# A change to a kernel

A Trainium2 kernel in Tile. Each change is traced through the code before it is run; then its result is given, and at the end why.

## The inputs

From the reference program:

~~~python
D_MODEL = 1024
BATCH = 1
SEQ = 1024
DEPTH = 2
N_MIXERS = 2
N_ATTN_LAYERS = (DEPTH + N_MIXERS - 1) // N_MIXERS
N_GMLP_LAYERS = DEPTH // N_MIXERS
HEAD_DIM = 64
N_HEADS = D_MODEL // HEAD_DIM
N_KV_HEADS = N_HEADS // 4
KV_GROUP = N_HEADS // N_KV_HEADS
Q_WIDTH = N_HEADS * HEAD_DIM
KV_WIDTH = N_KV_HEADS * HEAD_DIM
QKV_WIDTH = Q_WIDTH + 2 * KV_WIDTH
Q_BLOCK = 128
ROPE_THETA = 10000.0
ROPE_PAIRS_AXIS = HEAD_DIM // 4
GRID_W = 64
GMLP_FFN = 6 * D_MODEL
GMLP_HALF = GMLP_FFN // 2
GMLP_CHUNK = 128
GMLP_GROUPS = 16
GMLP_GROUP_WIDTH = GMLP_HALF // GMLP_GROUPS
MLP_HIDDEN = 4 * D_MODEL
N_MOD = 6
EPS = 1e-6
kernel_name = "hybrid_gqa_gmlp_adaln_encoder"
_drawn_inputs = setup_inputs
def setup_inputs(seed: int = 0) -> dict:
    key = jax.random.key(seed)
    ks = jax.random.split(key, 20)
    def nrm(k, shape, scale):
        return jax.random.normal(k, shape, jnp.float32) * scale
    return {
        "x": nrm(ks[0], (BATCH, SEQ, D_MODEL), 1.0),
        "c": nrm(ks[1], (BATCH, D_MODEL), 1.0),
        "ada_w": nrm(ks[2], (DEPTH, D_MODEL, N_MOD * D_MODEL), 0.5 * D_MODEL ** -0.5),
        "ada_b": nrm(ks[3], (DEPTH, N_MOD * D_MODEL), 0.01),
        "norm1_g": 1.0 + nrm(ks[4], (DEPTH, D_MODEL), 0.05),
        "norm2_g": 1.0 + nrm(ks[5], (DEPTH, D_MODEL), 0.05),
        "attn_w_qkv": nrm(ks[6], (N_ATTN_LAYERS, D_MODEL, QKV_WIDTH), D_MODEL ** -0.5),
        "attn_q_norm_g": 1.0 + nrm(ks[7], (N_ATTN_LAYERS, HEAD_DIM), 0.05),
        "attn_k_norm_g": 1.0 + nrm(ks[8], (N_ATTN_LAYERS, HEAD_DIM), 0.05),
        "attn_w_o": nrm(ks[9], (N_ATTN_LAYERS, Q_WIDTH, D_MODEL), Q_WIDTH ** -0.5),
        "gmlp_w_in": nrm(ks[10], (N_GMLP_LAYERS, D_MODEL, GMLP_FFN), D_MODEL ** -0.5),
        "gmlp_b_in": nrm(ks[11], (N_GMLP_LAYERS, GMLP_FFN), 0.01),
        "gmlp_ln_g": 1.0 + nrm(ks[12], (N_GMLP_LAYERS, GMLP_HALF), 0.05),
        "gmlp_ln_b": nrm(ks[13], (N_GMLP_LAYERS, GMLP_HALF), 0.01),
        "gmlp_w_s": nrm(ks[14], (N_GMLP_LAYERS, GMLP_GROUPS, GMLP_CHUNK, GMLP_CHUNK), GMLP_CHUNK ** -0.5),
        "gmlp_b_s": 1.0 + nrm(ks[15], (N_GMLP_LAYERS, GMLP_GROUPS, GMLP_CHUNK), 0.05),
        "gmlp_w_out": nrm(ks[16], (N_GMLP_LAYERS, GMLP_HALF, D_MODEL), GMLP_HALF ** -0.5),
        "mlp_w_in": nrm(ks[17], (DEPTH, D_MODEL, MLP_HIDDEN), D_MODEL ** -0.5),
        "mlp_w_out": nrm(ks[18], (DEPTH, MLP_HIDDEN, D_MODEL), MLP_HIDDEN ** -0.5),
    }
def setup_inputs(seed=0):
    import zlib
    import numpy as np
    out = dict(_drawn_inputs(seed))
    spreads = {}
    factors = {'norm1_g': 3.169,
     'attn_q_norm_g': 8.0,
     'attn_k_norm_g': 8.0,
     'gmlp_b_in': 8.0,
     'gmlp_ln_g': 5.684,
     'gmlp_ln_b': 48.039,
     'gmlp_b_s': 5.513}
    for name, (base, spread) in spreads.items():
        noise = np.random.default_rng([zlib.crc32(name.encode()), seed]).standard_normal(out[name].shape)
        drawn = base * np.exp(spread * noise) if base else spread * noise
        out[name] = __import__('jax').numpy.asarray(drawn.astype(out[name].dtype))
    for name, factor in factors.items():
        out[name] = (out[name] * factor).astype(out[name].dtype)
    return out
~~~

## The kernel

This version passes the check below.

~~~python
import math
from contextlib import ExitStack
import numpy as np
import concourse.bass as bass
import concourse.tile as tile
from concourse import mybir
from concourse._compat import with_exitstack
from concourse.masks import make_identity
F32 = mybir.dt.float32
F32R = mybir.dt.float32r
AF = mybir.ActivationFunctionType
ALU = mybir.AluOpType
AX = mybir.AxisListType
PSUM = bass.MemoryType.PSUM
P = 128
D = 1024
KT = 8
SEQ = 1024
HALF = 512
NH = 16
NKV = 4
HD = 64
EPS = 1e-6
CB = 512
INS = (
    "xT", "cond", "ada", "ada_b", "ng", "wqkv", "qkg", "wo", "wu", "wv", "bu", "bv",
    "lng", "lnb", "ws", "bs", "wgo", "wi", "wm", "rope", "sel",
)
@with_exitstack
def encoder_kernel(ctx: ExitStack, tc: tile.TileContext, t: dict, out: bass.AP):
    nc = tc.nc
    V, S, G, T = nc.vector, nc.scalar, nc.gpsimd, nc.tensor
    const = ctx.enter_context(tc.tile_pool(name="const", bufs=1))
    wpool = ctx.enter_context(tc.tile_pool(name="wpool", bufs=3))
    small = ctx.enter_context(tc.tile_pool(name="small", bufs=4))
    arena = ctx.enter_context(tc.tile_pool(name="arena", bufs=ARENA))
    uid = [0]
    def nm(s):
        uid[0] += 1
        return f"{s}_{uid[0]}"
    def pin(ins):
        tc.keep_in_program_order(ins)
    def slot(dt=F32, shape=(P, 512)):
        return arena.tile(list(shape), dt, tag="g", name=nm("g"))
    def f32(ap):
        return ap.bitcast(F32)
    ident = const.tile([P, P], F32, name="ident")
    make_identity(nc, ident)
    identr = const.tile([P, P], F32R, name="identr")
    V.tensor_copy(identr, ident)
    ones = const.tile([P, P], F32, name="ones")
    V.memset(ones, 1.0)
    epst = const.tile([P, 1], F32, name="epst")
    V.memset(epst, EPS)
    def load_w(src, shape, eng_hi, eng_lo, rpool=None):
        raw = (rpool or wpool).tile([P] + list(shape), F32, tag="wr", name=nm("wr"), bufs=None if rpool else RAW)
        nc.sync.dma_start(raw, src)
        hi = wpool.tile([P] + list(shape), F32R, tag="wh", name=nm("wh"))
        lo = wpool.tile([P] + list(shape), F32R, tag="wl", name=nm("wl"))
        if eng_hi is S:
            S.copy(hi, raw)
        else:
            eng_hi.tensor_copy(hi, raw)
        eng_lo.tensor_tensor(lo, raw, f32(hi), ALU.subtract)
        return hi, lo
    mod = const.tile([P, 2, 6, KT], F32, name="mod")
    adab = const.tile([P, 2, 6, KT], F32, name="adab")
    ng = const.tile([P, 2, 2, KT], F32, name="ng")
    amod = const.tile([P, 2, 2, KT], F32, name="amod")
    condb = const.tile([P, D], F32, name="condb")
    def mod_load(layer, j, k, rpool=None, pool_eng=False):
        raw = (rpool or wpool).tile([P, D], F32, tag="wr", name=nm("ada"), bufs=None if rpool else RAW)
        ld = nc.sync.dma_start(raw, t["ada"][layer, j * KT + k])
        if not rpool:
            pin(ld)
        acc = mod[:, layer, j, k : k + 1]
        if pool_eng:
            G.tensor_tensor(raw, raw, condb, ALU.mult)
            S.activation(raw, raw, AF.Identity, accum_out=acc)
            S.activation(acc, acc, AF.Identity, bias=adab[:, layer, j, k : k + 1])
        else:
            ins = V.scalar_tensor_tensor(raw, raw, 1.0, condb, ALU.mult, ALU.mult, accum_out=acc)
            if not rpool:
                pin(ins)
            V.tensor_tensor(acc, acc, adab[:, layer, j, k : k + 1], ALU.add)
    def mod_scale(layer, which, k):
        V.scalar_tensor_tensor(amod[:, layer, which, k : k + 1], mod[:, layer, 3 * which + 1, k : k + 1],
                               1.0, ng[:, layer, which, k : k + 1], ALU.add, ALU.mult)
    pending = [(0, j, k) for j in (2, 4, 3, 5) for k in range(KT)]
    pending += [(1, j, k) for j in (1, 0, 2, 4, 3, 5) for k in range(KT)]
    def mods(n, rpool=None):
        for _ in range(min(n, len(pending))):
            layer, j, k = pending.pop(0)
            mod_load(layer, j, k, rpool)
            if j in (1, 4):
                mod_scale(layer, j // 3, k)
    def rsqrt_small(ms, n):
        sd = small.tile([P, n], F32, tag="sd", name=nm("sd"))
        S.activation(sd, ms, AF.Sqrt)
        y = small.tile([P, n], F32, tag="y", name=nm("y"))
        V.reciprocal(y, sd)
        e = small.tile([P, n], F32, tag="e", name=nm("e"))
        V.tensor_tensor(e, y, y, ALU.mult)
        V.tensor_tensor(e, e, ms, ALU.mult)
        V.tensor_scalar(e, e, -0.5, 1.5, ALU.mult, ALU.add)
        r = small.tile([P, n], F32, tag="r", name=nm("r"))
        V.tensor_tensor(r, y, e, ALU.mult)
        return r
    def sq_sum(xt):
        acc = None
        for k in range(KT):
            sq = slot()
            S.activation(sq, xt[k], AF.Square)
            if acc is None:
                acc = sq
            else:
                V.tensor_tensor(acc, acc, sq, ALU.add)
        return acc
    def norm_rstd(acc, pp):
        ps = pp.tile([P, 4], F32, tag="mm", name=nm("ss"))
        for j in range(4):
            T.matmul(ps[:, j : j + 1], acc[:, j * P : (j + 1) * P], ones[:, 0:1], start=True, stop=True)
        ms = small.tile([P, 4], F32, tag="ms", name=nm("ms"))
        V.tensor_scalar(ms, ps, 1.0 / D, EPS, ALU.mult, ALU.add)
        r = rsqrt_small(ms, 4)
        dg = slot()
        for j in range(4):
            V.tensor_scalar_mul(dg[:, j * P : (j + 1) * P], ident, r[:, j : j + 1])
        ps = pp.tile([P, HALF], F32, tag="mm", name=nm("rb"))
        T.matmul(ps, ones, dg, start=True, stop=True)
        rb = slot()
        S.copy(rb, ps)
        return rb
    def norm_u(xk, layer, which, k, rb):
        u = slot()
        V.scalar_tensor_tensor(u, xk, amod[:, layer, which, k : k + 1], rb, ALU.mult, ALU.mult)
        return u
    def norm_hl(u, layer, which, k):
        sh = mod[:, layer, 3 * which, k : k + 1]
        hi = slot(F32R)
        S.activation(hi, u, AF.Identity, bias=sh)
        lo = slot(F32R)
        V.scalar_tensor_tensor(lo, u, sh, f32(hi), ALU.add, ALU.subtract)
        return hi, lo
    def norm(xt, layer, which, pp, acc=None):
        rb = norm_rstd(acc or sq_sum(xt), pp)
        us, hs = [], []
        for k in range(KT + 1):
            if k < KT:
                us.append(norm_u(xt[k], layer, which, k, rb))
            if k:
                hs.append(norm_hl(us[k - 1], layer, which, k - 1))
        return hs
    def load_x(hf):
        xs = []
        for k in range(KT):
            x_ = slot()
            nc.sync.dma_start(x_, t["xT"][k * P : (k + 1) * P, hf * HALF : (hf + 1) * HALF])
            xs.append(x_)
        return xs
    rowsum = const.tile([P, 8, NH], F32, name="rowsum")
    with ExitStack() as es:
        pp = es.enter_context(tc.tile_pool(name="ppq", bufs=8, space=PSUM))
        qraw = es.enter_context(tc.tile_pool(name="qraw", bufs=RAWQ))
        qn = {}
        kst = {}
        vt = {}
        def heads(ap, n):
            return ap[:, : n * HD].rearrange("p (h d) -> p h d", d=HD)
        def qk_rope(src, nh, i, tt):
            n = nh * HD
            dst, t2 = slot(), slot()
            ca = rt[i][0][:, tt * HD : (tt + 1) * HD].unsqueeze(1).broadcast_to([P, nh, HD])
            V.tensor_tensor(heads(dst, nh), heads(src, nh), ca, ALU.mult)
            xv, tv = heads(src, nh), heads(t2, nh)
            for a, b in ((0, 32), (32, 0)):
                sb = rt[i][1][:, tt * HD + a : tt * HD + a + 32].unsqueeze(1).broadcast_to([P, nh, 32])
                V.tensor_tensor(tv[:, :, a : a + 32], xv[:, :, b : b + 32], sb, ALU.mult)
            G.tensor_tensor(dst[:, :n], dst[:, :n], t2[:, :n], ALU.add)
            return dst
        def qkv_release(hf, cb, pss):
            n = 256 if cb == 0 else 512
            raws = []
            for j in range(4):
                raw = slot()
                S.copy(raw[:, :n], pss[j][:, :n])
                raws.append(raw)
                if cb == 0:
                    v_ = slot(F32R)
                    vv = v_.rearrange("p (g s d) -> p g s d", g=NKV, s=2)
                    pv = pss[j][:, 256:].rearrange("p (g d) -> p g d", g=NKV)
                    S.copy(vv[:, :, 0], pv)
                    V.tensor_tensor(vv[:, :, 1], pv, f32(vv[:, :, 0]), ALU.subtract)
                    vt[hf * 4 + j] = v_
            return raws
        def qkv_evac(hf, cb, raws):
            nh, i = (NKV, 1) if cb == 0 else (8, 0)
            n = nh * HD
            ss = small.tile([P, 4, nh], F32, tag="qss", name=nm("qss"))
            for j in range(4):
                sq = slot()
                S.activation(sq[:, :n], raws[j][:, :n], AF.Square)
                V.tensor_reduce(ss[:, j], heads(sq, nh), AX.X, ALU.add)
            ms = ss.rearrange("p a b -> p (a b)")
            V.tensor_scalar(ms, ms, 1.0 / HD, EPS, ALU.mult, ALU.add)
            r = rsqrt_small(ms, 4 * nh)
            kk = []
            def finish(j):
                dst = qk_rope(raws[j], nh, i, hf * 4 + j)
                G.tensor_tensor(heads(dst, nh), heads(dst, nh),
                                r[:, j * nh : (j + 1) * nh].unsqueeze(2).broadcast_to([P, nh, HD]), ALU.mult)
                return dst
            for j in range(4):
                if cb:
                    if hf and cb == 2:
                        deferred.append(lambda j=j: qn.update({(4 + j, 1): finish(j)}))
                    else:
                        qn[(hf * 4 + j, cb - 1)] = finish(j)
                    continue
                dst = finish(j)
                kh, kl = slot(F32R), slot(F32R)
                src = heads(dst, NKV).unsqueeze(2).broadcast_to([P, NKV, 2, HD])
                hv = kh.rearrange("p (g s d) -> p g s d", g=NKV, s=2)
                S.copy(hv, src)
                V.tensor_tensor(kl.rearrange("p (g s d) -> p g s d", g=NKV, s=2), src, f32(hv), ALU.subtract)
                kk.append((kh, kl))
            if cb == 0:
                kstacks(hf, kk)
        def kstacks(hf, kk):
            for g in range(NKV):
                for s in range(2):
                    pt = pp.tile([P, 512], F32R, tag="mm", name=nm("kt"))
                    for j in range(4):
                        T.transpose(pt[:, j * P : (j + 1) * P], kk[j][s][:, g * P : (g + 1) * P], identr)
                    d_ = slot(F32R)
                    S.copy(d_, f32(pt))
                    kst[(g, hf, s)] = d_
        def qkv_mm(hf, cbs, get_h):
            ps = {cb: [pp.tile([P, 512], F32, tag="mm", name=nm("qkv")) for j in range(4)] for cb in cbs}
            for kp in range(4):
                hp = get_h(kp)
                for cb in cbs:
                    wh, wl = load_w(t["wqkv"][cb, kp], (2, CB), S, G, qraw)
                    for i in range(2):
                        k = 2 * kp + i
                        for j in range(4):
                            p_ = ps[cb][j]
                            hh = hp[i][0][:, j * P : (j + 1) * P]
                            hl = hp[i][1][:, j * P : (j + 1) * P]
                            T.matmul(p_, hh, wh[:, i], start=k == 0, stop=False)
                            T.matmul(p_, hh, wl[:, i], start=False, stop=False)
                            T.matmul(p_, hl, wh[:, i], start=False, stop=k == KT - 1)
            return [ps[cb] for cb in cbs]
        deferred = []
        xs = load_x(0)
        nc.sync.dma_start(condb, t["cond"].broadcast_to([P, D]))
        acc0 = sq_sum(xs)
        S.activation(condb, condb, AF.Silu)
        for l in range(2):
            nc.sync.dma_start(adab[:, l], t["ada_b"][l])
            nc.sync.dma_start(ng[:, l], t["ng"][l])
        rb = norm_rstd(acc0, pp)
        hs = []
        xs1 = []
        def first_h(kp):
            us = []
            for k in (2 * kp, 2 * kp + 1):
                mod_load(0, 1, k, qraw)
                mod_scale(0, 0, k)
                mod_load(0, 0, k, qraw, True)
            for k in (2 * kp, 2 * kp + 1):
                us.append(norm_u(xs[k], 0, 0, k, rb))
            for i in range(2):
                hs.append(norm_hl(us[i], 0, 0, 2 * kp + i))
            if kp == 2:
                xs1.extend(load_x(1))
            return hs[2 * kp : 2 * kp + 2]
        pk, pq = qkv_mm(0, (0, 1), first_h)
        acc1 = sq_sum(xs1)
        rk = qkv_release(0, 0, pk)
        cs = [slot(), slot()]
        nc.sync.dma_start(cs[0], t["rope"][0])
        nc.sync.dma_start(cs[1], t["rope"][1])
        gb = slot()
        for i in range(2):
            for s in range(2):
                nc.sync.dma_start(gb[:, (2 * i + s) * HD : (2 * i + s + 1) * HD],
                                  t["qkg"][i, s : s + 1].broadcast_to([P, HD]))
        rt = []
        for i in range(2):
            row = []
            for s in range(2):
                r_ = slot()
                g_ = gb[:, (2 * i + s) * HD : (2 * i + s + 1) * HD]
                V.scalar_tensor_tensor(
                    r_.rearrange("p (a d) -> p a d", d=HD),
                    cs[s].rearrange("p (a d) -> p a d", d=HD),
                    0.125 if i == 0 else 1.0,
                    g_.unsqueeze(1).broadcast_to([P, 8, HD]), ALU.mult, ALU.mult)
                row.append(r_)
            rt.append(row)
        hs1 = norm(xs1, 0, 0, pp, acc1)
        rq = qkv_release(0, 1, pq)
        (ps,) = qkv_mm(0, (2,), lambda kp: hs[2 * kp : 2 * kp + 2])
        qkv_evac(0, 0, rk)
        qkv_evac(0, 1, rq)
        rq = qkv_release(0, 2, ps)
        (ps,) = qkv_mm(1, (0,), lambda kp: hs1[2 * kp : 2 * kp + 2])
        qkv_evac(0, 2, rq)
        rk = qkv_release(1, 0, ps)
        (ps,) = qkv_mm(1, (1,), lambda kp: hs1[2 * kp : 2 * kp + 2])
        qkv_evac(1, 0, rk)
        rq = qkv_release(1, 1, ps)
        (ps,) = qkv_mm(1, (2,), lambda kp: hs1[2 * kp : 2 * kp + 2])
        qkv_evac(1, 1, rq)
        rq = qkv_release(1, 2, ps)
        qkv_evac(1, 2, rq)
        del hs, hs1, xs, xs1, rb, ps, pk, pq, rk, rq, acc1
    ot = {}
    with ExitStack() as es:
        ppool = es.enter_context(tc.tile_pool(name="ppool", bufs=PBUFS))
        ps_s = es.enter_context(tc.tile_pool(name="ps_s", bufs=2, space=PSUM))
        ps_t = es.enter_context(tc.tile_pool(name="ps_t", bufs=TB, space=PSUM))
        ps_o = es.enter_context(tc.tile_pool(name="ps_o", bufs=OB, space=PSUM))
        def q_stage(qq, g):
            qh = []
            for j in range(2):
                q_ = qn[(2 * qq + j, g // 2)]
                src = q_[:, (g % 2) * 256 : (g % 2) * 256 + 256].rearrange("p (h d) -> p h d", h=4)
                d_ = slot(F32R)
                dv = d_.rearrange("p (h s d) -> p h s d", h=4, s=2)
                V.tensor_copy(dv[:, :, 0], src)
                V.tensor_tensor(dv[:, :, 1], src, f32(dv[:, :, 0]), ALU.subtract)
                qh.append(d_)
            return qh
        def q_trans(qh):
            qst = []
            for hp in range(2):
                pt = ps_t.tile([P, 512], F32R, tag="t", name=nm("qt"))
                for h in range(2):
                    for j in range(2):
                        pin(T.transpose(pt[:, (2 * h + j) * P : (2 * h + j + 1) * P],
                                        qh[j][:, (2 * hp + h) * P : (2 * hp + h + 1) * P], identr))
                d_ = slot(F32R)
                S.copy(d_, f32(pt))
                qst.append(d_)
            return qst
        class Unit:
            pass
        def s_stage(u, j):
            ps = ps_s.tile([P, SEQ], F32, tag="s", name=nm("s"))
            lhs = u.qst[u.h4 // 2][:, ((u.h4 % 2) * 2 + j) * P : ((u.h4 % 2) * 2 + j + 1) * P]
            for sh in range(2):
                for s in range(2):
                    pin(T.matmul(ps[:, sh * 512 : (sh + 1) * 512], lhs, kst[(u.g, sh, s)],
                                 start=s == 0, stop=s == 1))
            mx = small.tile([P, 1], F32, tag="mx", name=nm("mx"))
            pin(V.tensor_reduce(mx, ps, AX.X, ALU.max, negate=True))
            u.s.append((ps, mx))
        def e_stage(u, j):
            ps, mx = u.s[j]
            p_ = ppool.tile([P, SEQ], F32, tag="p", name=nm("p"))
            pin(S.activation(p_, ps, AF.Exp, bias=mx,
                             accum_out=rowsum[:, 2 * u.qq + j, u.head : u.head + 1]))
            u.p.append(p_)
        def t_stage(u, sp):
            pt = ps_t.tile([P, 512], F32, tag="t", name=nm("t"))
            for s in range(2):
                for j in range(2):
                    pin(T.transpose(pt[:, (2 * s + j) * P : (2 * s + j + 1) * P],
                                    u.p[j][:, (2 * sp + s) * P : (2 * sp + s + 1) * P], ident))
            pf = slot()
            pin(S.copy(pf, pt))
            u.t.append(pf)
        def h_stage(u, sp):
            pf = u.t[sp]
            hi, lo = slot(F32R), slot(F32R)
            pin(V.tensor_copy(hi, pf))
            e = V if sp in DVE_LO else G
            pin(e.tensor_tensor(lo, pf, f32(hi), ALU.subtract))
            u.pt.append((hi, lo))
        def v_stage(u, sp):
            if sp == 0:
                u.po = ps_o.tile([P, 256], F32, tag="o", name=nm("o"))
            hi, lo = u.pt[sp]
            for s in range(2):
                st = 2 * sp + s
                for part, src in ((0, hi), (1, lo)):
                    pin(T.matmul(u.po, vt[st][:, u.g * P : (u.g + 1) * P], src[:, s * 256 : (s + 1) * 256],
                                 start=st == 0 and part == 0, stop=st == 7 and part == 1))
            if sp < 3:
                return
            dt, hf = u.head // 2, u.qq // 2
            if (dt, hf) not in ot:
                ot[(dt, hf)] = slot()
            a = (u.head % 2) * 64
            b = 64 - a
            dst = ot[(dt, hf)][a : a + 64, (u.qq % 2) * 256 : (u.qq % 2) * 256 + 256]
            pin(S.copy(dst, u.po[b : b + 64]))
            u.fin = (dst, u.po[a : a + 64])
        def f_stage(u, _):
            dst, src = u.fin
            pin(V.tensor_tensor(dst, src, dst, ALU.add))
        stages = dict(s=s_stage, e=e_stage, t=t_stage, h=h_stage, v=v_stage, f=f_stage)
        units = []
        for qq in range(4):
            for g in range(NKV):
                for h4 in range(4):
                    u = Unit()
                    u.qq, u.g, u.h4, u.head = qq, g, h4, 4 * g + h4
                    u.s, u.p, u.t, u.pt = [], [], [], []
                    units.append(u)
        nu = len(units)
        nxt = q_trans(q_stage(0, 0))
        for i in range(nu + 2):
            u0 = units[i] if i < nu else None
            u1 = units[i - 1] if 0 < i <= nu else None
            u2 = units[i - 2] if i > 1 else None
            if u0:
                if i % 4 == 0:
                    qst = nxt
                u0.qst = qst
            for op in ORDER.split():
                f, w, j = op[0], int(op[1]), int(op[2])
                u = (u0, u1, u2)[w]
                if u:
                    stages[f](u, j)
            if i % 4 == 1 and i + 3 < nu:
                qh = q_stage(units[i + 3].qq, units[i + 3].g)
            if i % 4 == 2 and i + 2 < nu:
                nxt = q_trans(qh)
            if deferred:
                deferred.pop(0)()
            elif i % 2:
                mods(1)
        del qn, kst, vt
    pp = ctx.enter_context(tc.tile_pool(name="pp", bufs=8, space=PSUM))
    adar = ctx.enter_context(tc.tile_pool(name="adar", bufs=2))
    x = [None, None]
    def bank(s="mm"):
        return pp.tile([P, 512], F32, tag="mm", name=nm(s))
    sel = [slot(F32R, (32, 512)), slot(F32R, (32, 512))]
    for i in range(2):
        raw = slot(F32, (32, 512))
        nc.sync.dma_start(raw, t["sel"][:, i * 512 : (i + 1) * 512])
        V.tensor_copy(sel[i], raw)
    def wo_half(hf):
        ri = small.tile([P, 4, NH], F32, tag="ri", name=nm("ri"), bufs=1)
        V.reciprocal(ri, rowsum[:, 4 * hf : 4 * hf + 4])
        rs = small.tile([P, 4, 2, NH], F32R, tag="rs", name=nm("rs"), bufs=1)
        V.tensor_copy(rs[:, :, 0], ri)
        V.tensor_tensor(rs[:, :, 1], ri, f32(rs[:, :, 0]), ALU.subtract)
        pt = pp.tile([32, 512], F32R, tag="mm", name=nm("rt"))
        for j in range(4):
            T.transpose(pt[:, j * P : (j + 1) * P], rs[:, j].rearrange("p s h -> p (s h)"), identr)
        rT = slot(F32R, (32, 512))
        S.copy(rT, f32(pt))
        on = []
        for dt in range(8):
            pb = bank("bc")
            T.matmul(pb, sel[dt // 4][:, (dt % 4) * P : (dt % 4 + 1) * P], rT, start=True, stop=True)
            o_ = ot[(dt, hf)]
            V.tensor_tensor(o_, o_, pb, ALU.mult)
            hi, lo = slot(F32R), slot(F32R)
            S.copy(hi, o_)
            V.tensor_tensor(lo, o_, f32(hi), ALU.subtract)
            on.append((hi, lo))
        xs = load_x(hf)
        for m in range(KT):
            wh, wl = load_w(t["wo"][m], (KT, P), S, G)
            ps = bank("wo")
            for k in range(KT):
                T.matmul(ps, wh[:, k], on[k][0], start=k == 0, stop=False)
                T.matmul(ps, wh[:, k], on[k][1], start=False, stop=False)
                T.matmul(ps, wl[:, k], on[k][0], start=False, stop=k == KT - 1)
            V.scalar_tensor_tensor(xs[m], ps, mod[:, 0, 2, m : m + 1], xs[m], ALU.mult, ALU.add)
        x[hf] = xs
    def mlp_evac(ps):
        r = slot()
        S.activation(r, ps, AF.Relu)
        hi, lo = slot(F32R), slot(F32R)
        S.activation(hi, r, AF.Square)
        V.tensor_tensor(r, r, r, ALU.mult)
        V.tensor_tensor(lo, r, f32(hi), ALU.subtract)
        return hi, lo
    def mlp_in(layer, m, hs, hid, halves):
        mods(2, adar)
        wh, wl = load_w(t["wi"][layer, m], (KT, P), S, G)
        ps = {hf: bank("in") for hf in halves}
        for k in range(KT):
            for hf in halves:
                T.matmul(ps[hf], wh[:, k], hs[hf][k][0], start=k == 0, stop=False)
                T.matmul(ps[hf], wh[:, k], hs[hf][k][1], start=False, stop=False)
            for hf in halves:
                T.matmul(ps[hf], wl[:, k], hs[hf][k][0], start=False, stop=k == KT - 1)
        for hf in halves:
            hid[(m, hf)] = mlp_evac(ps[hf])
    def out_block(wsrc, g, hid, b, halves, done=None):
        for mp in range(4):
            wh, wl = load_w(wsrc[b, mp], (2, 4, P), S, G)
            for i in range(2):
                m = 2 * mp + i
                ps = {hf: bank("out") for hf in halves}
                for kt in range(4):
                    for hf in halves:
                        hi, lo = hid[(4 * b + kt, hf)]
                        T.matmul(ps[hf], wh[:, i, kt], hi, start=kt == 0, stop=False)
                        T.matmul(ps[hf], wh[:, i, kt], lo, start=False, stop=False)
                    for hf in halves:
                        hi, lo = hid[(4 * b + kt, hf)]
                        T.matmul(ps[hf], wl[:, i, kt], hi, start=False, stop=kt == 3)
                for hf in halves:
                    V.scalar_tensor_tensor(x[hf][m], ps[hf], g[:, m : m + 1], x[hf][m], ALU.mult, ALU.add)
                    if done:
                        done(hf, m)
    def mlp(layer, hA, normB, tail, done=None):
        hs = {0: hA}
        hid = {}
        for m in range(4):
            mlp_in(layer, m, hs, hid, (0,))
        hs[1] = normB()
        for m in range(4):
            mlp_in(layer, m, hs, hid, (1,))
        for b in range(1, 8):
            mlp_in(layer, 4 * b, hs, hid, (0, 1))
            out_block(t["wm"][layer], mod[:, layer, 5], hid, b - 1, (0, 1))
            for m in range(4 * b + 1, 4 * b + 4):
                mlp_in(layer, m, hs, hid, (0, 1))
        out_block(t["wm"][layer], mod[:, layer, 5], hid, 7, (0,), done)
        r = tail()
        out_block(t["wm"][layer], mod[:, layer, 5], hid, 7, (1,), done)
        return r
    wo_half(0)
    hA = norm(x[0], 0, 1, pp)
    wo_half(1)
    bu = const.tile([P, 24], F32, name="bu")
    lng = const.tile([P, 24], F32, name="lng")
    lnb = const.tile([P, 24], F32, name="lnb")
    nc.sync.dma_start(bu, t["bu"])
    nc.sync.dma_start(lng, t["lng"])
    nc.sync.dma_start(lnb, t["lnb"])
    def mlp0_tail():
        return norm(x[0], 1, 0, pp)
    def mlp0_normB():
        return norm(x[1], 0, 1, pp)
    hA = mlp(0, hA, mlp0_normB, mlp0_tail)
    pieces = {}
    for ct in range(24):
        i, r = divmod(ct, 3)
        if r == 0:
            pieces[ct] = ((2 * i, 0, P),)
        elif r == 1:
            pieces[ct] = ((2 * i, 0, 64), (2 * i + 1, 64, 64))
        else:
            pieces[ct] = ((2 * i + 1, 0, P),)
    ws = []
    bt = [slot() for _ in range(6)]
    def gmlp_consts():
        for i in range(4):
            w_ = slot()
            nc.sync.dma_start(w_, t["ws"][:, i * 512 : (i + 1) * 512])
            ws.append(w_)
        for i in range(4):
            ps = bank("rs")
            T.matmul(ps, ones, ws[i], start=True, stop=True)
            bb = slot()
            nc.sync.dma_start(bb, t["bs"][:, i * 512 : (i + 1) * 512].broadcast_to([P, 512]))
            for ct in range(24):
                for g, a, n in pieces[ct]:
                    if g // 4 == i:
                        V.scalar_tensor_tensor(
                            bt[ct // 4][a : a + n, (ct % 4) * P : (ct % 4 + 1) * P],
                            ps[a : a + n, (g % 4) * P : (g % 4 + 1) * P], lnb[a : a + n, ct : ct + 1],
                            bb[a : a + n, (g % 4) * P : (g % 4 + 1) * P], ALU.mult, ALU.add)
    def gmlp_half(hf, hs):
        st = small.tile([P, 4, 6, 6], F32, tag="st", name=nm("st"), bufs=2)
        vs = []
        for cb in range(6):
            ps = [bank("v") for _ in range(4)]
            bvt = slot()
            nc.sync.dma_start(bvt, t["bv"][:, cb * CB : (cb + 1) * CB].broadcast_to([P, CB]))
            for kp in range(4):
                wh, wl = load_w(t["wv"][cb, kp], (2, CB), S, G)
                for i in range(2):
                    k = 2 * kp + i
                    for j in range(4):
                        hh = hs[k][0][:, j * P : (j + 1) * P]
                        hl = hs[k][1][:, j * P : (j + 1) * P]
                        T.matmul(ps[j], hh, wh[:, i], start=k == 0, stop=False)
                        T.matmul(ps[j], hh, wl[:, i], start=False, stop=False)
                        T.matmul(ps[j], hl, wh[:, i], start=False, stop=k == KT - 1)
            row = []
            for j in range(4):
                v_ = slot()
                V.tensor_tensor(v_, ps[j], bvt, ALU.add)
                S.activation(v_, v_, AF.Gelu)
                V.bn_stats(st[:, j, cb], v_)
                row.append(v_)
            vs.append(row)
        mv = small.tile([P, 4, 2], F32, tag="mv", name=nm("mv"), bufs=2)
        for j in range(4):
            V.bn_aggr(mv[:, j], st[:, j].rearrange("p a b -> p (a b)"))
        ms = small.tile([P, 4], F32, tag="ms", name=nm("ms"))
        V.tensor_scalar(ms, mv[:, :, 1], EPS, None, ALU.add)
        r = rsqrt_small(ms, 4)
        nmr = small.tile([P, 4], F32, tag="nmr", name=nm("nmr"))
        V.scalar_tensor_tensor(nmr, mv[:, :, 0], -1.0, r, ALU.mult, ALU.mult)
        for cb in range(6):
            for j in range(4):
                V.tensor_scalar(vs[cb][j], vs[cb][j], r[:, j : j + 1], nmr[:, j : j + 1], ALU.mult, ALU.add)
        us = {}
        uv = {}
        def u_block(b):
            for ct in range(4 * b, 4 * b + 4):
                wh, wl = load_w(t["wu"][ct], (KT, P), S, G)
                ps = bank("u")
                for k in range(KT):
                    T.matmul(ps, wh[:, k], hs[k][0], start=k == 0, stop=False)
                    T.matmul(ps, wh[:, k], hs[k][1], start=False, stop=False)
                    T.matmul(ps, wl[:, k], hs[k][0], start=False, stop=k == KT - 1)
                u_ = slot()
                S.activation(u_, ps, AF.Gelu, bias=bu[:, ct : ct + 1])
                us[ct] = u_
        def mix_block(b):
            for ct in range(4 * b, 4 * b + 4):
                ps = bank("mix")
                c0 = (ct % 4) * P
                for j in range(4):
                    for g, a, n in pieces[ct]:
                        T.matmul(ps[a : a + n, j * P : (j + 1) * P], vs[b][j][:, c0 + a : c0 + a + n],
                                 ws[g // 4][:, (g % 4) * P : (g % 4 + 1) * P], start=True, stop=True)
                w_ = slot()
                V.scalar_tensor_tensor(
                    w_.rearrange("p (n q) -> p n q", n=4), ps.rearrange("p (n q) -> p n q", n=4),
                    lng[:, ct : ct + 1],
                    bt[ct // 4][:, c0 : c0 + P].unsqueeze(1).broadcast_to([P, 4, P]), ALU.mult, ALU.add)
                V.tensor_tensor(w_, w_, us.pop(ct), ALU.mult)
                hi, lo = slot(F32R), slot(F32R)
                S.copy(hi, w_)
                V.tensor_tensor(lo, w_, f32(hi), ALU.subtract)
                uv[(ct, hf)] = (hi, lo)
        u_block(0)
        for b in range(6):
            mix_block(b)
            if b < 5:
                u_block(b + 1)
            out_block(t["wgo"], mod[:, 1, 2], uv, b, (hf,))
    gmlp_consts()
    gmlp_half(0, hA)
    hB = norm(x[1], 1, 0, pp)
    gmlp_half(1, hB)
    hA = norm(x[0], 1, 1, pp)
    def store(hf, m):
        nc.sync.dma_start(out[m * P : (m + 1) * P, hf * HALF : (hf + 1) * HALF], x[hf][m])
    mlp(1, hA, lambda: norm(x[1], 1, 1, pp), lambda: None, store)
ARENA = 73
PBUFS = 4
RAW = 2
RAWQ = 4
DVE_LO = ()
TB = 3
OB = 1
ORDER = "s00 t10 t11 h10 e00 s01 h11 v20 v21 t12 e01 v22 v23 h12 t13 f20 h13"
def _pack(inp):
    a = {k: np.ascontiguousarray(v) for k, v in inp.items()}
    t = {}
    t["xT"] = a["x"][0].T
    t["cond"] = a["c"]
    t["ada"] = a["ada_w"].transpose(0, 2, 1).reshape(2, 48, P, D)
    t["ada_b"] = a["ada_b"].reshape(2, 6, KT, P).transpose(0, 3, 1, 2)
    t["ng"] = np.stack([a["norm1_g"], a["norm2_g"]], 1).reshape(2, 2, KT, P).transpose(0, 3, 1, 2)
    perm = np.concatenate([np.arange(0, HD, 2), np.arange(1, HD, 2)])
    hp = (np.arange(20)[:, None] * HD + perm[None]).reshape(-1)
    w = a["attn_w_qkv"][0]
    wq, wk, wv = w[:, hp[:1024]], w[:, hp[1024:1280]], w[:, 1280:]
    w = np.concatenate([wk, wv, wq], 1)
    t["wqkv"] = w.reshape(4, 2, P, 3, CB).transpose(3, 0, 2, 1, 4)
    sw = np.concatenate([perm[32:], perm[:32]])
    gq, gk = a["attn_q_norm_g"][0], a["attn_k_norm_g"][0]
    t["qkg"] = np.stack([np.stack([gq[perm], gq[sw]]), np.stack([gk[perm], gk[sw]])])
    t["wo"] = a["attn_w_o"][0].reshape(KT, P, KT, P).transpose(2, 1, 0, 3)
    gw = a["gmlp_w_in"][0]
    t["wu"] = gw[:, :3072].reshape(KT, P, 24, P).transpose(2, 1, 0, 3)
    t["wv"] = gw[:, 3072:].reshape(4, 2, P, 6, CB).transpose(3, 0, 2, 1, 4)
    t["bu"] = a["gmlp_b_in"][0, :3072].reshape(24, P).T
    t["bv"] = a["gmlp_b_in"][:, 3072:]
    t["lng"] = a["gmlp_ln_g"][0].reshape(24, P).T
    t["lnb"] = a["gmlp_ln_b"][0].reshape(24, P).T
    t["ws"] = a["gmlp_w_s"][0].transpose(2, 0, 1).reshape(P, 2048)
    t["bs"] = a["gmlp_b_s"].reshape(1, 2048)
    t["wgo"] = a["gmlp_w_out"][0].reshape(6, 4, P, 4, 2, P).transpose(0, 3, 2, 4, 1, 5)
    t["wi"] = a["mlp_w_in"].reshape(2, KT, P, 32, P).transpose(0, 3, 2, 1, 4)
    t["wm"] = a["mlp_w_out"].reshape(2, 8, 4, P, 4, 2, P).transpose(0, 1, 4, 3, 5, 2, 6)
    pos = np.arange(SEQ)
    row = (pos // 64 - 8).astype(np.float32)
    col = (pos % 64 - 32).astype(np.float32)
    inv = (10000.0 ** (-np.arange(16, dtype=np.float32) / np.float32(16))).astype(np.float32)
    ang = np.concatenate([row[:, None] * inv, col[:, None] * inv], -1).astype(np.float64)
    cos, sin = np.cos(ang), np.sin(ang)
    rope = np.stack([np.concatenate([cos, cos], -1), np.concatenate([-sin, sin], -1)]).astype(np.float32)
    t["rope"] = rope.reshape(2, 8, P, HD).transpose(0, 2, 1, 3).reshape(2, P, 512)
    sel = np.zeros((32, KT, P), np.float32)
    for dt in range(KT):
        for m in range(P):
            sel[2 * dt + m // 64, dt, m] = 1.0
            sel[16 + 2 * dt + m // 64, dt, m] = 1.0
    t["sel"] = sel.reshape(32, KT * P)
    return {k: np.ascontiguousarray(t[k]) for k in INS}
def kernel(**inputs):
    import concourse.bacc as _bacc
    from concourse.bass_utils import run_bass_kernel_spmd as _run
    t = _pack({k: np.asarray(v) for k, v in inputs.items()})
    nc = _bacc.Bacc("TRN2", target_bir_lowering=False, num_devices=1)
    arrays, aps = {}, {}
    for k, v in t.items():
        arrays[f"in_{k}_dram"] = v
        aps[k] = nc.dram_tensor(f"in_{k}_dram", v.shape, mybir.dt.from_np(v.dtype), kind="ExternalInput").ap()
    out = nc.dram_tensor("out_0_dram", (D, SEQ), F32, kind="ExternalOutput").ap()
    with tile.TileContext(nc) as tc:
        encoder_kernel(tc, aps, out)
    r = _run(nc, [arrays], core_ids=[0])
    got = r.results[0]["out_0_dram"]
    return np.ascontiguousarray(np.asarray(got).T)[None]
~~~

## The check

Each version is built for the chip and then run in the instruction-level simulator with its race detector on. The run must end, and the outputs must be finite and agree with the reference within bounds. A version can fail by a data race, a semaphore race, a deadlock, NaN or inf, wrong values, a read of memory that it has not written, or a refusal by the build. The simulator fills memory that was never written with NaN and refuses most reads of bytes that still belong to an earlier tile. Tile gives a tile its slot at its first write; tiles of one tag take their slots in the order in which the code first writes them, while other ready work may be reordered; a deadlock over slots is found when the kernel is built. The race detector takes semaphore waits and drains, with what follows from them, as order. Queue order serves between TensorE's matmuls and transposes, except in the row-tile case below; on another engine it does not order a compute instruction's write after an earlier compute instruction's read, whatever the distance. It also counts as data races, when nothing orders them, two engines on one PSUM bank and 32-partition quadrant, reads included; two matmuls from different row tiles of one tiling mode into one bank and quadrant; and two Pool instructions in which different Q7 cores both read or both write the same 16 partitions, the cores being counted from each operand's start partition. A wait on an engine's compute instruction covers its earlier compute instructions. Most reads of SBUF or PSUM bytes last written under another tensor's name are refused, padding included.

## Change 1, to the kernel above

~~~diff
--- before.py
+++ after.py
@@ -52,16 +52,49 @@
     V.memset(ones, 1.0)
     epst = const.tile([P, 1], F32, name="epst")
     V.memset(epst, EPS)
-    def load_w(src, shape, eng_hi, eng_lo, rpool=None):
-        raw = (rpool or wpool).tile([P] + list(shape), F32, tag="wr", name=nm("wr"), bufs=None if rpool else RAW)
+    kv, kw = (2, CB), (KT, P)
+    plan = [(("wqkv", cb, kp), kv) for kp in range(4) for cb in (0, 1)]
+    plan += [(("wqkv", cb, kp), kv) for cb in (2, 0, 1, 2) for kp in range(4)]
+    plan += [(("wo", m), kw) for _ in range(2) for m in range(KT)]
+    def plan_mlp(l):
+        p = [(("wi", l, m), kw) for _ in range(2) for m in range(4)]
+        for b in range(1, 8):
+            p += [(("wi", l, 4 * b), kw)]
+            p += [(("wm", l, b - 1, mp), (2, 4, P)) for mp in range(4)]
+            p += [(("wi", l, m), kw) for m in range(4 * b + 1, 4 * b + 4)]
+        return p + [(("wm", l, 7, mp), (2, 4, P)) for _ in range(2) for mp in range(4)]
+    plan += plan_mlp(0)
+    for _ in range(2):
+        plan += [(("wv", cb, kp), kv) for cb in range(6) for kp in range(4)]
+        plan += [(("wu", ct), kw) for ct in range(4)]
+        for b in range(6):
+            if b < 5:
+                plan += [(("wu", ct), kw) for ct in range(4 * b + 4, 4 * b + 8)]
+            plan += [(("wgo", b, mp), (2, 4, P)) for mp in range(4)]
+    plan += plan_mlp(1)
+    issued = []
+    def issue_w():
+        key, shape = plan[len(issued)]
+        rpool = qraw if key[0] == "wqkv" else wpool
+        raw = rpool.tile([P] + list(shape), F32, tag="wr", name=nm("wr"), bufs=RAWQ if rpool is qraw else RAW)
+        src = t[key[0]]
+        for i in key[1:]:
+            src = src[i]
         nc.sync.dma_start(raw, src)
         hi = wpool.tile([P] + list(shape), F32R, tag="wh", name=nm("wh"))
         lo = wpool.tile([P] + list(shape), F32R, tag="wl", name=nm("wl"))
-        if eng_hi is S:
-            S.copy(hi, raw)
-        else:
-            eng_hi.tensor_copy(hi, raw)
-        eng_lo.tensor_tensor(lo, raw, f32(hi), ALU.subtract)
+        S.copy(hi, raw)
+        G.tensor_tensor(lo, raw, f32(hi), ALU.subtract)
+        issued.append((key, hi, lo))
+    used = [0]
+    def load_w(*key):
+        i = used[0]
+        used[0] += 1
+        while len(issued) < min(i + 1 + AHEAD, len(plan)):
+            issue_w()
+        k, hi, lo = issued[i]
+        issued[i] = None
+        assert k == key, (k, key)
         return hi, lo
     mod = const.tile([P, 2, 6, KT], F32, name="mod")
     adab = const.tile([P, 2, 6, KT], F32, name="adab")
@@ -142,8 +175,8 @@
         lo = slot(F32R)
         V.scalar_tensor_tensor(lo, u, sh, f32(hi), ALU.add, ALU.subtract)
         return hi, lo
-    def norm(xt, layer, which, pp, acc=None):
-        rb = norm_rstd(acc or sq_sum(xt), pp)
+    def norm(xt, layer, which, rb=None):
+        rb = rb or norm_rstd(sq_sum(xt), pp)
         us, hs = [], []
         for k in range(KT + 1):
             if k < KT:
@@ -224,8 +257,7 @@
                 S.copy(hv, src)
                 V.tensor_tensor(kl.rearrange("p (g s d) -> p g s d", g=NKV, s=2), src, f32(hv), ALU.subtract)
                 kk.append((kh, kl))
-            if cb == 0:
-                kstacks(hf, kk)
+            return kk
         def kstacks(hf, kk):
             for g in range(NKV):
                 for s in range(2):
@@ -235,12 +267,14 @@
                     d_ = slot(F32R)
                     S.copy(d_, f32(pt))
                     kst[(g, hf, s)] = d_
-        def qkv_mm(hf, cbs, get_h):
+        def qkv_mm(hf, cbs, get_h, hooks=None):
             ps = {cb: [pp.tile([P, 512], F32, tag="mm", name=nm("qkv")) for j in range(4)] for cb in cbs}
             for kp in range(4):
+                if hooks and kp in hooks:
+                    hooks[kp]()
                 hp = get_h(kp)
                 for cb in cbs:
-                    wh, wl = load_w(t["wqkv"][cb, kp], (2, CB), S, G, qraw)
+                    wh, wl = load_w("wqkv", cb, kp)
                     for i in range(2):
                         k = 2 * kp + i
                         for j in range(4):
@@ -275,9 +309,19 @@
             if kp == 2:
                 xs1.extend(load_x(1))
             return hs[2 * kp : 2 * kp + 2]
+        st = {}
+        def get0(kp):
+            return hs[2 * kp : 2 * kp + 2]
+        def get1(kp):
+            return hs1[2 * kp : 2 * kp + 2]
+        def hook_norm1():
+            st["rq"] = qkv_release(0, 1, pq)
+            st["rb"] = norm_rstd(acc1, pp)
         pk, pq = qkv_mm(0, (0, 1), first_h)
         acc1 = sq_sum(xs1)
         rk = qkv_release(0, 0, pk)
+        (ps,) = qkv_mm(0, (2,), get0, {1: hook_norm1})
+        hs1 = norm(xs1, 0, 0, st["rb"])
         cs = [slot(), slot()]
         nc.sync.dma_start(cs[0], t["rope"][0])
         nc.sync.dma_start(cs[1], t["rope"][1])
@@ -299,23 +343,20 @@
                     g_.unsqueeze(1).broadcast_to([P, 8, HD]), ALU.mult, ALU.mult)
                 row.append(r_)
             rt.append(row)
-        hs1 = norm(xs1, 0, 0, pp, acc1)
-        rq = qkv_release(0, 1, pq)
-        (ps,) = qkv_mm(0, (2,), lambda kp: hs[2 * kp : 2 * kp + 2])
-        qkv_evac(0, 0, rk)
-        qkv_evac(0, 1, rq)
-        rq = qkv_release(0, 2, ps)
-        (ps,) = qkv_mm(1, (0,), lambda kp: hs1[2 * kp : 2 * kp + 2])
-        qkv_evac(0, 2, rq)
+        kk = qkv_evac(0, 0, rk)
+        rq2 = qkv_release(0, 2, ps)
+        (ps,) = qkv_mm(1, (0,), get1, {2: lambda: kstacks(0, kk)})
+        qkv_evac(0, 1, st["rq"])
         rk = qkv_release(1, 0, ps)
-        (ps,) = qkv_mm(1, (1,), lambda kp: hs1[2 * kp : 2 * kp + 2])
-        qkv_evac(1, 0, rk)
+        (ps,) = qkv_mm(1, (1,), get1)
+        kk1 = qkv_evac(1, 0, rk)
+        qkv_evac(0, 2, rq2)
         rq = qkv_release(1, 1, ps)
-        (ps,) = qkv_mm(1, (2,), lambda kp: hs1[2 * kp : 2 * kp + 2])
+        (ps,) = qkv_mm(1, (2,), get1, {2: lambda: kstacks(1, kk1)})
         qkv_evac(1, 1, rq)
         rq = qkv_release(1, 2, ps)
         qkv_evac(1, 2, rq)
-        del hs, hs1, xs, xs1, rb, ps, pk, pq, rk, rq, acc1
+        del hs, hs1, xs, xs1, rb, ps, pk, pq, rk, rq, rq2, kk, kk1, acc0, acc1, st
     ot = {}
     with ExitStack() as es:
         ppool = es.enter_context(tc.tile_pool(name="ppool", bufs=PBUFS))
@@ -467,7 +508,7 @@
             on.append((hi, lo))
         xs = load_x(hf)
         for m in range(KT):
-            wh, wl = load_w(t["wo"][m], (KT, P), S, G)
+            wh, wl = load_w("wo", m)
             ps = bank("wo")
             for k in range(KT):
                 T.matmul(ps, wh[:, k], on[k][0], start=k == 0, stop=False)
@@ -485,7 +526,7 @@
         return hi, lo
     def mlp_in(layer, m, hs, hid, halves):
         mods(2, adar)
-        wh, wl = load_w(t["wi"][layer, m], (KT, P), S, G)
+        wh, wl = load_w("wi", layer, m)
         ps = {hf: bank("in") for hf in halves}
         for k in range(KT):
             for hf in halves:
@@ -497,7 +538,7 @@
             hid[(m, hf)] = mlp_evac(ps[hf])
     def out_block(wsrc, g, hid, b, halves, done=None):
         for mp in range(4):
-            wh, wl = load_w(wsrc[b, mp], (2, 4, P), S, G)
+            wh, wl = load_w(*wsrc, b, mp)
             for i in range(2):
                 m = 2 * mp + i
                 ps = {hf: bank("out") for hf in halves}
@@ -523,15 +564,15 @@
             mlp_in(layer, m, hs, hid, (1,))
         for b in range(1, 8):
             mlp_in(layer, 4 * b, hs, hid, (0, 1))
-            out_block(t["wm"][layer], mod[:, layer, 5], hid, b - 1, (0, 1))
+            out_block(("wm", layer), mod[:, layer, 5], hid, b - 1, (0, 1))
             for m in range(4 * b + 1, 4 * b + 4):
                 mlp_in(layer, m, hs, hid, (0, 1))
-        out_block(t["wm"][layer], mod[:, layer, 5], hid, 7, (0,), done)
+        out_block(("wm", layer), mod[:, layer, 5], hid, 7, (0,), done)
         r = tail()
-        out_block(t["wm"][layer], mod[:, layer, 5], hid, 7, (1,), done)
+        out_block(("wm", layer), mod[:, layer, 5], hid, 7, (1,), done)
         return r
     wo_half(0)
-    hA = norm(x[0], 0, 1, pp)
+    hA = norm(x[0], 0, 1)
     wo_half(1)
     bu = const.tile([P, 24], F32, name="bu")
     lng = const.tile([P, 24], F32, name="lng")
@@ -540,9 +581,9 @@
     nc.sync.dma_start(lng, t["lng"])
     nc.sync.dma_start(lnb, t["lnb"])
     def mlp0_tail():
-        return norm(x[0], 1, 0, pp)
+        return norm(x[0], 1, 0)
     def mlp0_normB():
-        return norm(x[1], 0, 1, pp)
+        return norm(x[1], 0, 1)
     hA = mlp(0, hA, mlp0_normB, mlp0_tail)
     pieces = {}
     for ct in range(24):
@@ -580,7 +621,7 @@
             bvt = slot()
             nc.sync.dma_start(bvt, t["bv"][:, cb * CB : (cb + 1) * CB].broadcast_to([P, CB]))
             for kp in range(4):
-                wh, wl = load_w(t["wv"][cb, kp], (2, CB), S, G)
+                wh, wl = load_w("wv", cb, kp)
                 for i in range(2):
                     k = 2 * kp + i
                     for j in range(4):
@@ -612,7 +653,7 @@
         uv = {}
         def u_block(b):
             for ct in range(4 * b, 4 * b + 4):
-                wh, wl = load_w(t["wu"][ct], (KT, P), S, G)
+                wh, wl = load_w("wu", ct)
                 ps = bank("u")
                 for k in range(KT):
                     T.matmul(ps, wh[:, k], hs[k][0], start=k == 0, stop=False)
@@ -644,19 +685,20 @@
             mix_block(b)
             if b < 5:
                 u_block(b + 1)
-            out_block(t["wgo"], mod[:, 1, 2], uv, b, (hf,))
+            out_block(("wgo",), mod[:, 1, 2], uv, b, (hf,))
     gmlp_consts()
     gmlp_half(0, hA)
-    hB = norm(x[1], 1, 0, pp)
+    hB = norm(x[1], 1, 0)
     gmlp_half(1, hB)
-    hA = norm(x[0], 1, 1, pp)
+    hA = norm(x[0], 1, 1)
     def store(hf, m):
         nc.sync.dma_start(out[m * P : (m + 1) * P, hf * HALF : (hf + 1) * HALF], x[hf][m])
-    mlp(1, hA, lambda: norm(x[1], 1, 1, pp), lambda: None, store)
+    mlp(1, hA, lambda: norm(x[1], 1, 1), lambda: None, store)
 ARENA = 73
 PBUFS = 4
 RAW = 2
 RAWQ = 4
+AHEAD = 1
 DVE_LO = ()
 TB = 3
 OB = 1
~~~

### Trace

1. The hunks in order.
- `load_w` becomes `plan`, `issue_w` and a keyed `load_w` that issues `AHEAD` entries early: tags `wr` (qraw 4, wpool 2), `wh`, `wl` (wpool 3 each).
- `norm` loses its `pp` parameter and takes `rb`; `pp` is now a closure name.
- `qkv_evac` returns `kk` instead of calling `kstacks`.
- `qkv_mm` gains `hooks`, run at the top of a `kp` trip: PSUM tag `mm` of `ppq`, 8 banks.
- `hook_norm1` runs `qkv_release(0, 1, pq)` and `norm_rstd(acc1, pp)` inside `qkv_mm(0, (2,))`; rope tables move later.
- The evacuations are reordered; `kstacks` runs at `kp` 2 of later calls: `mm` banks, arena tag `g`.
- The remaining hunks change call sites to keys; `AHEAD = 1`.

2. Does `plan` match the call order that `assert k == key` tests?
- Entries 0 to 7: `kp` outer, `cb` in (0, 1), as in `qkv_mm(0, (0, 1))`. Entries 8 to 23: `cb` 2, 0, 1, 2, matching the four later calls.
- Entries 24 to 39: `wo` 0..7 twice.
- `plan_mlp`: `wi` 0..3 twice; for each b, `wi` 4b, four `wm` of b-1, `wi` 4b+1..4b+3; `wm` 7 twice. `mlp` calls the same.
- gMLP: 24 `wv`, `wu` 0..3, then per b `wu` of block b+1 (b < 5) and four `wgo`. `mix_block` loads nothing.
- Shapes (2, 512), (8, 128), (2, 4, 128) equal the old arguments; `src[i]` chained yields the same slices. The assert holds throughout.

3. Names. `pp` inside `norm` resolves to the latest binding in `encoder_kernel`: the late calls come after `pp = ctx.enter_context(...)`, and the early call passes `st["rb"]`, a tile tested by `rb or`. A tile's truth value is not printed, so nothing rests on it. `del ... hs1, kk, st` of closure cells is legal Python 3. `gmlp_half` assigns its own local `st`. `rt` is built before the first `qkv_evac`.

4. The prefetch across the pool boundary. The last `load_w("wqkv", 2, 3)` has i = 23, so `len(issued)` is driven to 25 and entry 24, `("wo", 0)`, is issued. `rpool = qraw if key[0] == "wqkv" else wpool` sends it to `wpool`, which lives on `ctx`. Its raw tile takes one `wr` slot, freed after `S.copy` and the subtract. `hi` and `lo` hold one of three slots each through attention, where nothing else writes `wh` or `wl`. The pinned `mod_load` tiles of `wr` follow it in write order and it needs nothing from attention. Closed by `wpool` lifetime.

5. Slots of `wh`/`wl`. With `AHEAD = 1`, entry i+1 is written in program order before the matmuls of entry i. It needs the slot of entry i-2, whose readers all precede it. Three slots cover i-1, i, i+1. In `qraw`, `first_h` adds four `wr` tiles per trip, each released by its own reduction, none waiting on a later entry.

6. PSUM banks in `qkv_mm(0, (2,), get0, {1: hook_norm1})`.
- `pk` and `pq` hold 8 banks. `qkv_release(0, 0, pk)` frees 4.
- `kp` 0 first-writes the four new tiles into those: 8 held.
- At `kp` 1 `qkv_release(0, 1, pq)` frees 4 with ScalarE copies that need only `pq` and arena slots; `ss` and `rb` then take 2.
- Write order of the tag is ps0..3, `ss`, `rb`, and each release precedes its taker. No cycle.

7. Banks in the `kstacks` hooks. Before `qkv_mm(1, (0,))`, `rq2 = qkv_release(0, 2, ps)` frees the earlier four. The call holds 4; eight `kt` tiles rotate through the other 4, each freed by `S.copy(d_, f32(pt))`. The transposes sit between accumulating matmuls. The Trainium skill, "PSUM — Partial Sum Buffer", states that the clearing covers only the bank holding the output, and each `kt` tile of 2 KiB has its own bank, so the open groups keep their bits. The same holds for `ss` and `rb` in step 6 and for `kstacks(1, kk1)`.

8. Arena tag `g`, 73 slots: can the deferred releases exhaust it? A tile lives from first write to last read in program order, and first writes keep that order.
- After `qkv_mm(0, (0, 1))`: `hs` 16, `xs1` 8; `xs`, `rb`, `us` are dead. 24.
- `acc1` 1 (plus one temporary), `rk` 4, `vt` 4: 33.
- Hook: `st["rq"]` 4: 37; `acc1` dies, `dg` comes and dies, `rb` 1: 37. End of the call: `hs` dies: 21.
- `norm`: `hs1` 16 in, `xs1` 8 and `rb` out: 28 (`hs1` 16, `rk` 4, `vt` 4, `rq` 4).
- `rt` 4: 32, with `cs` and `gb` as 3 temporaries.
- `qkv_evac(0, 0)`: `kk` 8 in, `rk` out: 36. `rq2`: 40.
- `kstacks(0)`: peak 48, then 40.
- `qkv_evac(0, 1)`: raws become `qn`: 40. `qkv_release(1, 0)`: 48.
- `qkv_evac(1, 0)`: 52. `qkv_evac(0, 2)`: 52. `qkv_release(1, 1)`: 56.
- `kstacks(1)`: `kk1` tiles are read up to g = 3, so up to 64 at the eighth copy; then 56. `hs1` dies: 40.
- `qkv_evac(1, 1)`: 40; `qkv_release(1, 2)`: 44.
The peak is 64 of 73. Entering attention the set is `kst` 16, `vt` 8, `qn` 12, raws 4, `rt` 2, as before the change.

9. Can running ahead close a cycle? `qkv_release(1, 1)` raws come before the `kst` tiles in `g` order and depend on matmuls of `qkv_mm(1, (1,))`, earlier in both tags. Each tile waits only for releases whose readers come earlier in the program, as steps 5 to 8 count, so program order itself is a feasible schedule.

10. Small tags `r` and `qss`, 4 slots each. `r` of `qkv_evac(1, 2)` stays live for the deferred `finish`; it is the last `r` before attention ends. `r` from `hook_norm1` dies in `dg`. `qss` tiles die in `rsqrt_small`. At most two are live.

11. Written before read? `kk` is bound before the hook's lambda runs at `kp` 2, and `kh`, `kl` are written whole over 512 columns. `kst[(g, hf, s)]` exists for both halves before attention. `qn[(j, 0)]`, `qn[(j, 1)]`, `qn[(4 + j, 0)]` are set by the three query evacuations. `acc1` is summed before the hook. `hs1` is assigned before `get1` runs. For `cb` nonzero `kk` returns empty and is unused.

12. Space and operands. No new tag or shape: `wr` in `wpool` was already 4 KiB times `RAW`, and `bufs=RAWQ` equals the pool's 4. `mod_load` still passes `bufs=None` on the same `qraw` tag, which resolves to the same 4. `S.copy` and `G.tensor_tensor` touch SBUF only, all from partition 0. Neighbouring GpSimd instructions use the same partitions per core. No block with waits was removed; dependencies follow the tiles.

13. Weighing. No certain fault was found. The residual risk is a slot deadlock, from the arena peak of 64 against 73 or from the pinned attention order beside the early `("wo", 0)` entry, then a builder objection to explicit `bufs`. The riskiest new access is the `kstacks` transposes between open accumulation groups, closed by `pt = pp.tile([P, 512], F32R, tag="mm", ...)` taking its own bank. The forecast is a pass.

Verdict before the run: it passes the check (chance of passing: 82 in 100).

### Result

The version passed the check.

## Why change 1 passed

A near version deadlocked:

~~~text
DeadlockException: Deadlock detected!
Tile ss_135_642 (needed by I-643, InstMatmult from kernel.py::155) is waiting for a slot of tag 'mm' of pool 'ppq' (bufs=8); all of that tag's slots are held by qkv_128_608, qkv_129_609, qkv_130_610, qkv_131_611, qkv_30_165, qkv_31_166, qkv_32_167, qkv_33_168.
Tile wh_225_943 (needed by I-945, InstTensorCopy from kernel.py::86) is waiting for a slot of tag 'wh' of pool 'wpool' (bufs=3); all of that tag's slots are held by wh_152_708, wh_155_738, wh_222_913.
[cut]
~~~

From that version to this one:

~~~diff
--- before.py
+++ after.py
@@ -316,6 +316,6 @@
             return hs1[2 * kp : 2 * kp + 2]
         def hook_norm1():
+            st["rq"] = qkv_release(0, 1, pq)
             st["rb"] = norm_rstd(acc1, pp)
-            st["rq"] = qkv_release(0, 1, pq)
         pk, pq = qkv_mm(0, (0, 1), first_h)
         acc1 = sq_sum(xs1)
@@ -699,5 +699,5 @@
 RAW = 2
 RAWQ = 4
-AHEAD = 2
+AHEAD = 1
 DVE_LO = ()
 TB = 3
~~~

The tightest place is tag `mm` of `ppq`, 8 banks, at `kp` 1 of `qkv_mm(0, (2,), get0, {1: hook_norm1})`. The four `pq` tiles and the call's own four tiles fill all 8, and `norm_rstd` needs a bank for `ss`.

The deciding rule comes from the check's statement, not from a skill page: tiles of one tag are first written in code order. `st["rq"] = qkv_release(0, 1, pq)` stands first in the hook, so its four `raw` tiles precede `dg` and `rb` in tag `g`. Their copies need only `pq` and arena slots; 4 banks come free before `ss` is written.

The near version had `norm_rstd` first. The message shows `ss_135_642` waiting while eight `qkv` tiles hold the slots. Counting the calls of `nm` gives 30 to 33 to `pq` and 128 to 131 to the new call. The printed part does not close the cycle; the code does. Every `S.copy(raw[:, :n], pss[j][:, :n])` that frees a bank writes a `g` tile ordered behind `dg`, and `dg` needs `r`, which needs `ss`. The `wh_225_943` wait is likely downstream: the holders' matmuls need `hs1`, hence `rb`. The other differing line, `AHEAD`, makes no cycle of its own: at 2, entry i+2 takes the slots of entry i-1, whose matmuls precede it in the program.

In the kernel before the change, `norm(xs1, 0, 0, pp, acc1)` also preceded the `pq` release, but it ran before `qkv_mm(0, (2,))` took the four banks freed from `pk`.

The trace in hindsight. Step 6 decided it: 8 banks held, `pq` released before `ss`; step 9 supplied the ordering argument.

Step 8 overcounts. "peak 48" is 46, at the sixth copy: the four `kh` tiles are last read at g = 3, s = 0, before the seventh. It also keeps `hs` and `hs1` whole to the end of their last calls, and counts `rt[1]`, two tiles, past its last read in `qkv_evac(1, 0)`. At the hook, `kp` 0 has already read four `hs` tiles for the last time, so 37 is 33. At `kstacks(1)`, `kp` 0 and 1 have done so for eight `hs1` tiles, so "up to 64 at the eighth copy" is 52 at the sixth, and "then 56" is 46. The peak of 64 in steps 8 and 13 is 54 of 73, after `qkv_release(1, 1)`.

Step 13 named the `kstacks` transposes as riskiest; the near run points to `hook_norm1`. Step 12 (`bufs=None` beside `bufs=RAWQ`) rested on unprinted builder behaviour. The pass settles that, and the slot-deadlock doubts. Step 3's `rb or` was no new risk: the kernel before the change already tested a tile in `acc or sq_sum(xt)`, and a false value would only compute `rb` again. A chip run: not run.

To carry over. When an allocation is moved inside a loop whose PSUM tag is already full, count the banks at that point and check that the instruction that frees one writes its destination tile, in that tile's own tag order, before any tile that depends on the new allocation.
